# A change to a kernel

A Trainium2 kernel in Tile for eight cores. Each change is traced through the code before it is run; then its result is given, and at the end why.

## The inputs

From the reference program:

~~~python
D_MODEL = 1024
BATCH = 1
SEQ = 256
DEPTH = 1
DEC_BATCH = 1
DEC_SEQ = 2048
PAST_LEN = 256
GRID_W = 64
CONV_DIM = 512
CONV_WIDTH = 31
N_HEADS = 8
QK_NOPE = 64
QK_ROPE = 32
V_DIM = 64
Q_LORA = 256
KV_LORA = 128
N_EXPERTS = 16
EXPERT_FF = 512
EC_FACTOR = 2
ROPE_BASE = 10000.0
Q_BLOCK = 128
EPS = 1e-6
IN_SIZES = (2 * CONV_DIM, Q_LORA, KV_LORA, QK_ROPE, 2 * D_MODEL)
IN_COLS = sum(IN_SIZES)
IN_SPLITS = tuple(int(s) for s in np.cumsum(IN_SIZES)[:-1])
kernel_name = 'hybrid_conformer_mla_ec_moe_diffusion_step'
~~~

The reference program's inputs, by name, type and shape, before any split over the cores:

~~~text
x_prompt: bfloat16 [1, 256, 1024]
x_sample: bfloat16 [1, 2048, 1024]
cache_ckv: bfloat16 [1, 1, 256, 128]
cache_kpe: bfloat16 [1, 1, 256, 32]
c: bfloat16 [1, 1024]
c_ctx: bfloat16 [1024]
w_ada: bfloat16 [1, 1024, 6144]
b_ada: bfloat16 [1, 6144]
norm1: bfloat16 [1, 1024]
w_in: bfloat16 [1, 1024, 3488]
conv_dw: bfloat16 [1, 31, 512]
conv_dw_b: bfloat16 [1, 512]
conv_ln_g: bfloat16 [1, 512]
conv_ln_b: bfloat16 [1, 512]
w_conv_out: bfloat16 [1, 512, 1024]
q_norm: bfloat16 [1, 256]
w_qb: bfloat16 [1, 256, 768]
kv_norm: bfloat16 [1, 128]
w_kvb: bfloat16 [1, 128, 1024]
w_o_mla: bfloat16 [1, 512, 1024]
w_out: bfloat16 [1, 1024, 1024]
norm2: bfloat16 [1, 1024]
w_router: bfloat16 [1, 1024, 16]
w_e_gate: bfloat16 [1, 16, 1024, 512]
w_e_up: bfloat16 [1, 16, 1024, 512]
w_e_down: bfloat16 [1, 16, 512, 1024]
final_norm: bfloat16 [1024]
~~~

## The kernel

This version passes the check below. Parts that the changes do not touch are left out, as marked.

~~~python
import numpy as np
import ml_dtypes
import concourse.bass as bass
from concourse import mybir
F32 = mybir.dt.float32
F32R = mybir.dt.float32r
F16 = mybir.dt.float16
BF16 = mybir.dt.bfloat16
I32 = mybir.dt.int32
U32 = mybir.dt.uint32
AF = mybir.ActivationFunctionType
OP = mybir.AluOpType
AX = mybir.AxisListType
ALL = ("core_a", "core_b", "hbm")
GROUPS = [list(range(8))]
EPS = 1e-6
def input_shard_spec():
    return {
        "w_ada": (None, None, ALL),
        "b_ada": (None, ALL),
        "w_qb": (None, None, ALL),
        "w_kvb": (None, None, ALL),
        "w_e_gate": (None, ALL, None, None),
        "w_e_up": (None, ALL, None, None),
        "w_e_down": (None, ALL, None, None),
    }
def _tables():
    n, half = 2048, 16
    rows = n // 64
    r = np.repeat(np.arange(rows), 64).astype(np.float32)
    c = np.tile(np.arange(64), rows).astype(np.float32)
    fr = (10000.0 ** (-np.arange(0, half, 2, dtype=np.float32) / half)).astype(np.float32)
    ar, ac = r[:, None] * fr, c[:, None] * fr
    cos = np.concatenate([np.cos(ar), np.cos(ar), np.cos(ac), np.cos(ac)], 1).astype(np.float32)
    sin = np.concatenate([-np.sin(ar), np.sin(ar), -np.sin(ac), np.sin(ac)], 1).astype(np.float32)
    tok = np.concatenate([cos, sin], 1)
    return tok, np.ascontiguousarray(tok.T)
def kernel(tc, ins, outs, dbg=None):
    nc = tc.nc
    P = 128
# ... lines 41 to 64 left out
    NR = 4
# ... lines 66 to 69 left out
    caps = np.tile(np.array([256.0, 32.0], np.float32), (128, 1))
# ... lines 71 to 84 left out
    with es:
        const = es.enter_context(tc.tile_pool(name="const", bufs=1))
        dram = es.enter_context(tc.tile_pool(name="dram", bufs=1, space=bass.MemoryType.DRAM))
        ps = es.enter_context(tc.tile_pool(name="ps", bufs=4, space=bass.MemoryType.PSUM))
        wk = es.enter_context(tc.tile_pool(name="wk", bufs=2))
        arena = es.enter_context(tc.tile_pool(name="arena", bufs=1))
        def A(shape, dt, off, name):
            return arena.tile(shape, dt, name=name, offset=off)
        R2, R3, R4, R5, R6, R7, R8, R9, R10 = 55808, 88064, 103936, 112128, 122304, 135456, 144672, 149792, 157984
        def mmt(shape=None, dt=F32):
            return ps.tile(shape or [P, 512], dt, tag="mm", bufs=4, name="mmt")
        def dump(name, ap, eng=None):
            if dbg is not None and name in dbg:
                (eng or nc.sync).dma_start(dbg[name], ap)
        V, S, G, T = nc.vector, nc.scalar, nc.gpsimd, nc.tensor
        id32 = const.tile([P, P], F32, name="id32")
        id16 = const.tile([P, P], F16, name="id16")
        idbf = const.tile([P, P], BF16, name="idbf")
        vrows = const.tile([64, P], BF16, name="vrows")
# ... lines 104 to 108 left out
        wsrc = ins["w_ada"][0].rearrange("(k p) c -> p k c", p=P)
        wisrc = ins["w_in"][0].rearrange("(k p) c -> p k c", p=P)
        nc.sync.dma_start(vrows[0:8, :], ins["c"][0, :].rearrange("(k p) -> k p", p=P))
        nc.sync.dma_start(vrows[8:16, :], ins["c_ctx"][:].rearrange("(k p) -> k p", p=P))
        nc.scalar.dma_start(idbf[:], c_idbf[:, :])
        nc.sync.dma_start(vrows[16:24, :], ins["norm1"][0, :].rearrange("(k p) -> k p", p=P))
        nc.scalar.dma_start(vrows[24:30, :], ins["b_ada"][0, :].rearrange("(k p) -> k p", p=P))
        nc.gpsimd.dma_start(vrows[30:34, :], ins["conv_dw_b"][0, :].rearrange("(k p) -> k p", p=P))
        nc.gpsimd.dma_start(vrows[34:38, :], ins["conv_ln_g"][0, :].rearrange("(k p) -> k p", p=P))
        nc.gpsimd.dma_start(vrows[38:42, :], ins["conv_ln_b"][0, :].rearrange("(k p) -> k p", p=P))
        nc.gpsimd.dma_start(vrows[42:50, :], ins["norm2"][0, :].rearrange("(k p) -> k p", p=P))
        dwr = const.tile([31, 512], BF16, name="dwr")
        nc.gpsimd.dma_start(dwr[:], ins["conv_dw"][0])
        for k in range(0, 8, 2):
            (nc.sync if k % 4 == 0 else nc.scalar).dma_start(wada[:, k:k + 2, :], wsrc[:, k:k + 2, :])
        nc.sync.dma_start(xt[0:128, 1, :], x_s[0, bass.ds(pid * 256 + 66, 128), :])
        nc.sync.dma_start(xt[62:128, 0, :], x_s[0, bass.ds(pid * 256, 66), :])
        nc.sync.dma_start(xt[0:62, 2, :], x_s[0, bass.ds(pid * 256 + 194, 62), :])
        nc.sync.dma_start(xt[30:62, 0, :], x_p[0, bass.ds(pid * 32, 32), :])
        nc.sync.dma_start(xt[0:15, 0, :], x_p[0, bass.ds(left * 32 + 17, 15), :])
        nc.sync.dma_start(xt[15:30, 0, :], x_p[0, bass.ds(right * 32, 15), :])
        nc.sync.dma_start(xt[62:77, 2, :], x_s[0, bass.ds(left * 256 + 241, 15), :])
        nc.sync.dma_start(xt[77:92, 2, :], x_s[0, bass.ds(right * 256, 15), :])
        nc.sync.dma_start(id32[:], c_id32[:, :])
        nc.sync.dma_start(id16[:], c_id16[:, :])
        nc.sync.dma_start(winA[:, :, 1024:1440], wisrc[:, :, 1024:1440])
        qkg = const.tile([P, 384], BF16, name="qkg")
        nc.sync.dma_start(qkg[:, 0:256], ins["q_norm"][0:1, :].broadcast_to([P, 256]))
        nc.sync.dma_start(qkg[:, 256:384], ins["kv_norm"][0:1, :].broadcast_to([P, 128]))
        rtok = const.tile([P, 3, 64], F32, name="rtok")
        nc.sync.dma_start(rtok[:, 1:3, :], c_tok[bass.ds(pid * 256, 256), :].rearrange("(a p) f -> p a f", p=P))
        V.memset(rtok[:, 0, 0:32], 1.0)
        V.memset(rtok[:, 0, 32:64], 0.0)
        mask = const.tile([P, 2], F32, name="mask")
        nc.sync.dma_start(mask[:], c_msk[bass.ds(pid, 1), :, :].rearrange("o p t -> (o p) t"))
        wkv = const.tile([P, 128], BF16, name="wkv")
        nc.sync.dma_start(wkv[:], ins["w_kvb"][0])
        wqr = const.tile([P, 2, 96], BF16, name="wqr")
        nc.sync.dma_start(wqr[:], ins["w_qb"][0].rearrange("(k p) c -> p k c", p=P))
        cck = const.tile([P, 2, 128], BF16, name="cck")
        nc.sync.dma_start(cck[:], ins["cache_ckv"][0, 0].rearrange("(a p) f -> p a f", p=P))
        ckp = const.tile([P, 2, 32], BF16, name="ckp")
        nc.sync.dma_start(ckp[:], ins["cache_kpe"][0, 0].rearrange("(a p) f -> p a f", p=P))
        for h in range(2):
            nc.sync.dma_start(winA[:, :, 512 - 512 * h:1024 - 512 * h], wisrc[:, :, 512 - 512 * h:1024 - 512 * h])
        rfeat = A([P, 2048], F32, R9, "rfeat")
        nc.sync.dma_start(rfeat[64:128, :], c_feat[:, :])
        wco = A([P, 4, 1024], BF16, R4, "wco")
        for q4 in range(4):
            c0 = 1440 + q4 * 512
            nc.sync.dma_start(winG[:, :, c0 - 1440:c0 - 928], wisrc[:, :, c0:c0 + 512])
            if q4 == 1:
                nc.sync.dma_start(wco[:], ins["w_conv_out"][0].rearrange("(k p) c -> p k c", p=P))
        onesh = const.tile([P, P], F16, name="onesh")
        V.memset(onesh[:], 1.0 / 512)
        onesb = const.tile([P, P], BF16, name="onesb")
        V.memset(onesb[:], 1.0 / 512)
        epst = const.tile([P, 1], F32, name="epst")
        V.memset(epst[:], EPS)
        negh = const.tile([P, 4], F32, name="negh")
        V.memset(negh[:], -0.5)
        pv = mmt([P, 512], BF16)
        T.transpose(pv[:, 0:64], vrows[:], idbf[0:64, 0:64])
        vc = const.tile([P, 64], F32, name="vc")
        V.tensor_copy(vc[:], pv[:, 0:64])
        sg = wk.tile([P, 16], F32, name="sg")
        S.activation(sg[:], vc[:, 0:16], AF.Tanh, scale=0.5)
        sl = wk.tile([P, 16], F32, name="sl")
        V.scalar_tensor_tensor(sl[:], sg[:], 1.0, vc[:, 0:16], OP.add, OP.mult)
        V.tensor_scalar(sl[:], sl[:], 0.5, None, OP.mult)
        st = const.tile([P, 8, 4], F16, name="st")
        for w in range(2):
            V.tensor_copy(st[:, :, w], sl[:, w * 8:(w + 1) * 8])
            V.tensor_tensor(st[:, :, 2 + w], sl[:, w * 8:(w + 1) * 8], st[:, :, w], OP.subtract)
        pm = mmt([P, 512])
        for j in range(6):
            for k in range(8):
                T.matmul(pm[:, j * 4:j * 4 + 4], wada[:, k, j * 128:(j + 1) * 128], st[:, k, :], start=(k == 0), stop=(k == 7))
        mtmp = wk.tile([P, 6, 4], F32, name="mtmp")
        V.tensor_copy(mtmp[:].rearrange("p a b -> p (a b)"), pm[:, 0:24])
        mloc = const.tile([P, 6, 2], F32, name="mloc")
        V.tensor_tensor(mloc[:], mtmp[:, :, 0:2], mtmp[:, :, 2:4], OP.add)
        V.tensor_tensor(mloc[:], mloc[:], vc[:, 24:30].unsqueeze(2).to_broadcast([P, 6, 2]), OP.add)
        mall = const.tile([P, 8, 12], F32, name="mall")
        with tc.collective(replica_groups=GROUPS, shared_outs=[mall[:]], sems=1) as cc:
            (recv,) = cc.sems
            inc = cc.remote_dma_broadcast_einops(mall[:], mloc[:].rearrange("p a b -> p (a b)"), remote_sem=recv, repeat="R p f -> S p R f")
            cc.wait_inc(recv, inc, acquire=[mall[:]])
        ss = const.tile([P, 4], F32, name="ss")
        V.memset(ss[:], 1.0)
        rs = const.tile([P, 4], F32, name="rs")
        xT = A([P, 8, 348], F32, R2 + 18432, "xT")
        xs = [None] * 3
        for t in (1, 0, 2):
            n = 128 if t < 2 else 92
            junk = wk.tile([P, 1024], BF16, name="junk", bufs=1)
            S.activation(junk[0:n, :], xt[0:n, t, :], AF.Square, accum_out=ss[0:n, t:t + 1])
        G.tensor_scalar(rs[:], ss[:], 1.0 / 1024, EPS, OP.mult, OP.add)
        G.tensor_tensor(rs[:], rs[:], negh[:], OP.pow)
        for t in (1, 0, 2):
            n = 128 if t < 2 else 92
            xs[t] = A([P, 1024], F32, R2 + 6144 + t * 4096, f"xs{t}")
            V.tensor_scalar(xs[t][0:n, :], xt[0:n, t, :], rs[0:n, t:t + 1], None, OP.mult)
        for k in range(8):
            px = mmt()
            for t in range(3):
                n = 128 if t < 2 else 92
# ... lines 216 to 218 left out
        a1 = const.tile([P, 8, 2], F32, name="a1")
        V.scalar_tensor_tensor(a1[:], mv[:, 8:16, :], 1.0, vc[:, 16:24].unsqueeze(2).to_broadcast([P, 8, 2]), OP.add, OP.mult)
        sh1 = mv
        hh = A([P, 8, 348], F16, R5, "hh")
        hl = A([P, 8, 288], F16, R5 + 5568, "hl")
        for k in range(8):
            htmp = wk.tile([P, 288], F32, name="htmp")
# ... lines 226 to 230 left out
        for (a, m) in ((0, 0), (15, 1), (318, 0), (333, 1)):
            G.tensor_scalar(hh[:, :, a:a + 15], hh[:, :, a:a + 15], mask[:, m:m + 1], None, OP.mult)
        snd = A([P, 7, 288], F16, R10, "snd")
        G.memset(snd[:, 6, :], 0.0)
        TT = ((0, 32), (32, 128), (160, 128))
        kvout = const.tile([32, 160], BF16, name="kvout")
        qs = const.tile([P, 6], F32, name="qs")
        V.memset(qs[:], 1.0)
        qr = const.tile([P, 6], F32, name="qr")
        pqs = [ps.tile([P, 512], F32, tag=tg, bufs=2, name="pq") for tg in ("o", "o", "st")]
# ... lines 241 to 244 left out
        for t, (o, n) in enumerate(TT):
# ... lines 246 to 250 left out
            junk = wk.tile([P, 1024], BF16, name="junk", bufs=1)
# ... lines 252 to 254 left out
        for t, (o, n) in enumerate(TT):
# ... lines 256 to 264 left out
            ksw = wk.tile([P, 32], F32, name="ksw")
# ... lines 266 to 283 left out
            V.tensor_tensor(snd[96:128, 6, o:o + n], pt[0:32, 384:384 + n], snd[64:96, 6, o:o + n], OP.subtract)
        gat = A([P, 8, 7, 288], F16, R2, "gat")
        kvd = dram.tile([32, 8, 160], BF16, name="kvd")
        with tc.collective(replica_groups=GROUPS, shared_outs=[gat[:], kvd[:]], sems=2) as cc:
# ... lines 288 to 295 left out
        dwT = const.tile([P, 4, 32], BF16, name="dwT")
        V.tensor_scalar(dwT[:, :, 0:31], pdw[:, 0:128].rearrange("p (a b) -> p a b", a=4)[:, :, 0:31], 0.5, None, OP.mult)
        hgb = const.tile([P, 8], F32, name="hgb")
        V.tensor_scalar(hgb[:], vc[:, 34:42], 0.5, None, OP.mult)
        diags = []
        for ch in range(4):
            dg = A([P, 31, 128], BF16, (R3, R3 + 7936, R7, R3)[ch], f"diag{ch}")
            diags.append(dg)
            G.tensor_tensor(dg[:], idbf[:].unsqueeze(1).to_broadcast([P, 31, 128]), dwT[:, ch, 0:31].unsqueeze(2).to_broadcast([P, 31, 128]), OP.mult)
        vt = A([P, 4, 348], F16, R6, "vt")
        cv = A([P, 4, 288], F32, R6 + 2784, "cv")
        cvh = A([P, 4, 288], F16, R6 + 9696, "cvh")
        for ch in range(4):
            pb = mmt()
            for k in range(8):
                T.matmul(pb[:, 0:348], winA[:, k, 512 + ch * 128:640 + ch * 128], hh[:, k, :], start=(k == 0), stop=(k == 7))
            sgb = wk.tile([P, 348], F32, name="sgb", bufs=1)
# ... lines 313 to 318 left out
        def conv_taps():
            for ch in range(4):
                pc = ps.tile([P, 512], F32, tag="o", bufs=2, name="pc")
                for tap in range(31):
                    T.matmul(pc[:, 0:318], diags[ch][:, tap, :], vt[:, ch, tap:tap + 318], start=(tap == 0), stop=(tap == 30))
                    if tap % 4 == 3:
                        yield
                S.activation(cv[:, ch, 0:32], pc[:, 0:32], AF.Identity, bias=vc[:, 30 + ch:31 + ch])
                S.activation(cv[:, ch, 32:288], pc[:, 62:318], AF.Identity, bias=vc[:, 30 + ch:31 + ch])
                V.tensor_copy(cvh[:, ch, :], cv[:, ch, :])
                yield
        cs = A([P, 4, 288], F16, R6 + 9696, "cs")
        def conv_norm():
            pmu = mmt()
            for ch in range(4):
                T.matmul(pmu[:, 0:288], onesh[:], cvh[:, ch, :], start=(ch == 0), stop=(ch == 3))
            sqb = A([P, 4, 288], BF16, R6 + 7392, "sqb")
            V.tensor_tensor(cv[:], cv[:], pmu[:, 0:288].unsqueeze(1).to_broadcast([P, 4, 288]), OP.subtract)
            S.activation(sqb[:], cv[:], AF.Square)
            yield
            yield
            pva = mmt()
            for ch in range(4):
                T.matmul(pva[:, 0:288], onesb[:], sqb[:, ch, :], start=(ch == 0), stop=(ch == 3))
            lr = A([P, 288], F32, R6 + 12000, "lr")
            S.activation(lr[:], pva[:, 0:288], AF.Sqrt, bias=epst[:, 0:1])
            V.reciprocal(lr[:], lr[:])
            V.tensor_tensor(cv[:], cv[:], lr[:].unsqueeze(1).to_broadcast([P, 4, 288]), OP.mult)
            yield
            yield
            for ch in range(4):
                V.tensor_scalar(cv[:, ch, :], cv[:, ch, :], hgb[:, ch:ch + 1], hgb[:, 4 + ch:5 + ch], OP.mult, OP.add)
                S.activation(cs[:, ch, :], cv[:, ch, :], AF.Tanh)
                V.scalar_tensor_tensor(cs[:, ch, :], cs[:, ch, :], 1.0, cv[:, ch, :], OP.add, OP.mult)
            yield
        mrow = const.tile([P, 2, 48], F32, name="mrow")
        V.tensor_copy(mrow[:], mv.rearrange("p g w -> p w g"))
        t2 = wk.tile([P, 2, 8], F32, name="t2")
# ... lines 357 to 362 left out
        mr = const.tile([96, P], F32, name="mr")
        V.tensor_copy(mr[:], pr[0:96, 0:128])
        mr16 = const.tile([96, P], F16, name="mr16")
        V.tensor_copy(mr16[:], pr[0:96, 0:128])
        mdram = dram.tile([2, 48, P], F32, name="mdram")
        nc.sync.dma_start(mdram[:].rearrange("w g p -> (w g) p"), mr[:])
        mdram16 = dram.tile([2, 48, P], F16, name="mdram16")
        nc.sync.dma_start(mdram16[:].rearrange("w g p -> (w g) p"), mr16[:])
        wq = const.tile([P, 2, 128], BF16, name="wq")
# ... lines 372 to 374 left out
        KA = A([97, 2560], F32R, 0, "KA")
        QA = A([97, 2304], F32R, 10240, "QA")
        ckT = A([P, 256], BF16, 19456, "ckT")
        ckP = A([P, 2, 8, 32], F16, 19968, "ckP")
        VA = A([P, 20, 128], F16, R8, "VA")
        V.tensor_copy(KA[96:97, :], onesh[96:97, 0:1].to_broadcast([1, 2560]))
        V.tensor_scalar(KA[96:97, :], KA[96:97, :], 512.0, None, OP.mult)
        G.memset(VA[:, :, 64:128], 1.0)
        id32r = const.tile([P, P], F32R, name="id32r")
        V.tensor_copy(id32r[:], id32[:])
        one1 = const.tile([P, 1], F32, name="one1")
# ... lines 386 to 397 left out
        def cpr(h, a=0, n=256):
            return ckP[:, h, :, :].rearrange("p a b -> p (a b)")[:, a:a + n]
        QS = QA[:, 0:2048].rearrange("p (b r t) -> p r b t", b=4, r=8)
# ... lines 401 to 416 left out
        def build_q(m):
# ... lines 418 to 425 left out
            if m < 4:
                for r in range(2):
                    (S.copy if r else V.tensor_copy)(QS[0:64, 2 * m + r, :, :], pq[0:64, r * 256:r * 256 + 256].rearrange("p (b t) -> p b t", b=4))
                qm = wk.tile([P, 512], F32, name="qm", bufs=1)
# ... lines 430 to 435 left out
        def build_v(g):
# ... lines 437 to 448 left out
            V.tensor_copy(VA[:, g * 8:g * 8 + cnt, 0:64], pvv[:, 0:cnt * 64].rearrange("p (a b) -> p a b", a=cnt))
        cg = A([P, 8, 288], F16, R7, "cg")
        ga = A([P, 8, 288], F16, R7 + 4608, "ga")
        def gate(j):
            pg = mmt()
            for k in range(8):
                T.matmul(pg[:, 0:288], winG[:, k, j * 128:128 + j * 128], hh[:, k, 30:318], start=(k == 0), stop=(k == 7))
            S.activation((cg if j < 8 else ga)[:, j % 8, :], pg[:, 0:288], AF.Tanh, scale=0.5)
        def wco_unit(j):
            pg = mmt()
            for k in range(4):
                T.matmul(pg[:, 0:288], wco[:, k, j * 128:(j + 1) * 128], cs[:, k, :], start=(k == 0), stop=(k == 3))
            V.scalar_tensor_tensor(cg[:, j, :], cg[:, j, :], 1.0, pg[:, 0:288], OP.add, OP.mult)
        def kvq():
            for m in range(4):
                build_k(m)
                yield
                build_q(m)
                yield
            build_k(4)
            yield
            build_q(4)
            yield
            for m in range(3):
                build_v(m)
                yield
        def gates():
            for j in range(16):
                gate(j)
                yield
        def wcos():
            for j in range(8):
                wco_unit(j)
                yield
        def chain(*gens):
            for g in gens:
                yield from g
        def merge(*streams):
            live = [[g, n, 0] for g, n in streams]
            while live:
                st_ = min(live, key=lambda z: z[2] / z[1])
                try:
                    next(st_[0])
                    st_[2] += 1
                except StopIteration:
                    live.remove(st_)
        def view(t_, a, t):
            o, n = TT[t]
            return t_[:, a * o:a * o + a * n].rearrange("p (a f) -> p a f", a=a)
        def pass1(b):
            tiles = range(16, 18) if b == 4 else range(4 * b, 4 * b + 4)
            keysets = [(2304, 256)] if b == 4 else [(i * 512, 512 if i < 4 else 256) for i in range(5)]
            for z in tiles:
                mx = wk.tile([P, 5], F32, name="mx", bufs=3)
                for i, (k0, n) in enumerate(keysets):
                    p1 = mmt()
                    T.matmul(p1[:, 0:n], QA[0:96, z * 128:z * 128 + 128], KA[0:96, k0:k0 + n], start=True, stop=True)
                    V.tensor_reduce(mx[:, i:i + 1], p1[:, 0:n], AX.X, OP.max)
                    yield
                V.tensor_reduce(Z[:, z, 96:97], mx[:, 0:len(keysets)], AX.X, OP.max, negate=True)
            n = 128 * len(tiles)
            pz = mmt()
            for i, z in enumerate(tiles):
                T.matmul(pz[0:97, i * 128:(i + 1) * 128], Z[:, z, :], id16[:], start=True, stop=True)
            S.copy(QA[96:97, b * 512:b * 512 + n], pz[96:97, 0:n])
            yield
        def pass2(b, odst):
            chunks = range(18, 20) if b == 4 else range(18)
            n = 256 if b == 4 else 512
            po = ps.tile([P, 512], F32, tag="o", bufs=2, name="po")
            pend = []
            def pv(last):
                ch, pe, first = pend.pop(0)
                T.matmul(po[:, 0:n], VA[:, ch, :], pe[:, 0:n], start=first, stop=last)
            for i, ch in enumerate(chunks):
                pS = ps.tile([P, 512], F32, tag="st", bufs=2, name="pS")
                T.matmul(pS[:, 0:n], KA[:, ch * 128:(ch + 1) * 128], QA[:, b * 512:b * 512 + n], start=True, stop=True)
                pe = wk.tile([P, 512], F16, name="pe", bufs=4)
# ... lines 527 to 533 left out
            srow = wk.tile([65, 512], F32, name="srow", bufs=1)
# ... lines 535 to 539 left out
            rc4 = wk.tile([P, 4], F32, name="rc4")
            V.reciprocal(rc4[:, 0:nq], pr_[:, 0:nq])
            rrep = wk.tile([P, 4, 64], F32R, name="rrep", bufs=1)
            V.tensor_copy(rrep[:, 0:nq, :], rc4[:, 0:nq].unsqueeze(2).to_broadcast([P, nq, 64]))
            yield
            pb_ = mmt()
            for i in range(nq):
                T.matmul(pb_[0:64, i * 128:(i + 1) * 128], rrep[:, i, :], id32r[:], start=True, stop=True)
            rc = wk.tile([64, 512], F32, name="rc", bufs=1)
# ... lines 549 to 551 left out
        def exchange_o(t):
            src, dst = view(osb, 8, t), view(oal, 8, t)
            with tc.collective(replica_groups=GROUPS, shared_outs=[dst], sems=1) as cc:
                (s0,) = cc.sems
                inc = cc.remote_dma_broadcast_einops(dst, src, remote_sem=s0, rearrange="R p S f -> S p R f")
                cc.wait_inc(s0, inc, acquire=[dst])
        def tail(t):
            o, n = TT[t]
            w = 1 if t == 0 else 0
            o8, o4 = view(oal, 8, t), view(oap, 4, t)
            o8 = o8.rearrange("p (k two) f -> p two k f", two=2)
            V.tensor_copy(o4[0:64], o8[:, 0])
            V.tensor_copy(o4[64:128], o8[:, 1])
            for g in range(2):
# ... lines 566 to 569 left out
                aog = wk.tile([P, 4, 128], F32, name="aog", bufs=1)
                p3 = pa[:].rearrange("p (b c) -> p b c", b=4)[:, :, 0:n]
                V.scalar_tensor_tensor(aog[:, :, 0:n], ga[:, 4 * g:4 * g + 4, o:o + n], 1.0, p3, OP.add, OP.mult)
                V.tensor_tensor(mix[:, 4 * g:4 * g + 4, o:o + n], aog[:, :, 0:n], cg[:, 4 * g:4 * g + 4, o:o + n], OP.add)
                yield
            for hf in range(2):
                po = mmt()
                for k in range(8):
                    T.matmul(po[0:n, :], mix[:, k, o:o + n], wout[:, k, hf * 512:(hf + 1) * 512], start=(k == 0), stop=(k == 7))
                c = slice(hf * 512, (hf + 1) * 512)
                V.tensor_tensor(x2[0:n, t, c], po[0:n, :], rowv["g1", w][0:n, c], OP.mult)
                (G if hf == 0 else V).tensor_tensor(x2[0:n, t, c], x2[0:n, t, c], xm[0:n, t, c], OP.add)
                yield
            junk = wk.tile([P, 1024], BF16, name="junk", bufs=1)
            S.activation(junk[0:n, :], x2[0:n, t, :], AF.Square, accum_out=s2[0:n, t:t + 1])
            G.tensor_scalar(r2[0:n, t:t + 1], s2[0:n, t:t + 1], 1.0 / 1024, EPS, OP.mult, OP.add)
            G.tensor_tensor(r2[0:n, t:t + 1], r2[0:n, t:t + 1], negh[0:n, 0:1], OP.pow)
            h2 = A([P, 1024], F32, 47616, f"h2_{t}")
            for hf in range(2):
                c = slice(hf * 512, (hf + 1) * 512)
                V.scalar_tensor_tensor(h2[0:n, c], x2[0:n, t, c], r2[0:n, t:t + 1], rowv["A2", w][0:n, c], OP.mult, OP.mult)
                (G if hf == 0 else V).tensor_tensor(h2[0:n, c], h2[0:n, c], rowv["B2", w][0:n, c], OP.add)
            h2b = wk.tile([P, 1024], BF16, name="h2b", tag="b2k")
            S.copy(h2b[0:n, :], h2[0:n, :])
            nc.sync.dma_start(h2d_in[t][:, :], h2b[0:n, :])
            h2T = A([P, 8, 128], F32, 47616 + 4096, f"h2T{t}")
            for g in (1, 0):
                ph = mmt()
                for b in range(4):
                    T.transpose(ph[:, b * 128:b * 128 + n], h2[0:n, (g * 4 + b) * 128:(g * 4 + b + 1) * 128], id32[0:n, 0:n])
                p3 = ph[:].rearrange("p (b c) -> p b c", b=4)[:, :, 0:n]
                (S.copy if g else V.tensor_copy)(h2T[:, g * 4:g * 4 + 4, 0:n], p3)
                yield
            pl = mmt()
            for k in (4, 5, 6, 7, 0, 1, 2, 3):
                T.matmul(pl[0:n, 0:16], h2T[:, k, 0:n], wr32[:, k, :], start=(k == 4), stop=(k == 3))
            yield
            nm = wk.tile([P, 2], F32, name="nm")
            V.tensor_reduce(nm[0:n, 0:1], pl[0:n, 0:16], AX.X, OP.max, negate=True)
            ex = wk.tile([P, 16], F32, name="ex")
            S.activation(ex[0:n, :], pl[0:n, 0:16], AF.Exp, bias=nm[0:n, 0:1], accum_out=nm[0:n, 1:2])
            V.reciprocal(nm[0:n, 1:2], nm[0:n, 1:2])
            V.tensor_scalar(ex[0:n, :], ex[0:n, :], nm[0:n, 1:2], None, OP.mult)
            ex3 = wk.tile([P, 16, 3], BF16, name="ex3")
            for i in range(3):
                V.tensor_copy(ex3[0:n, :, i], ex[0:n, :])
                if i < 2:
                    V.tensor_tensor(ex[0:n, :], ex[0:n, :], ex3[0:n, :, i], OP.subtract)
            yield
            pt = mmt([P, 1024], BF16)
            T.transpose(pt[0:48, 0:n], ex3[0:n, :, :].rearrange("p a b -> p (a b)"), idbf[0:n, 0:n])
            V.tensor_copy(affT[:, o:o + n], pt[0:48, 0:n])
            yield
        def gather_h2(t):
            n = TT[t][1]
            dst = h2d[HB[t]:HB[t] + 8 * n, :]
            with tc.collective(replica_groups=GROUPS, shared_outs=[dst], sems=1) as cc:
                (s0,) = cc.sems
                inc = cc.remote_dma_broadcast_einops(dst, h2d_in[t][:, :], remote_sem=s0, repeat="R t d -> S (R t) d")
                cc.wait_inc(s0, inc, acquire=[dst])
        def ov(t, b):
            return view(osb, 8, t) if t == 0 else view(osb, 8, t)[:, :, (b % 2) * 64:(b % 2) * 64 + 64]
        def run(g):
            for _ in g:
                pass
        def rest(t):
            yield from tail(t)
            gather_h2(t)
            yield
        taps = conv_taps()
        for _ in range(17):
            next(taps)
        merge((taps, 17), (kvq(), 13))
        Z = A([P, 18, 97], F16, R3 + 12288, "Z")
        G.memset(Z[:], 0.0)
        merge((chain(conv_norm(), gates(), wcos()), 29), (chain(pass1(4), pass1(0)), 24))
        lp = es.enter_context(tc.tile_pool(name="lp", bufs=1))
        wo = A([P, 4, 1024], BF16, R2, "wo")
        nc.sync.dma_start(wo[:], ins["w_o_mla"][0].rearrange("(k p) c -> p k c", p=P))
        wout = A([P, 8, 1024], BF16, R2 + 8192, "wout")
        nc.sync.dma_start(wout[:], ins["w_out"][0].rearrange("(k p) c -> p k c", p=P))
        xm = A([P, 3, 1024], BF16, R2 + 24576, "xm")
        nc.sync.dma_start(xm[0:32, 0, :], x_p[0, bass.ds(pid * 32, 32), :])
        nc.sync.dma_start(xm[:, 1:3, :], x_s[0, bass.ds(pid * 256, 256), :].rearrange("(a p) f -> p a f", p=P))
        wr = lp.tile([P, 8, 16], BF16, name="wr")
        nc.sync.dma_start(wr[:], ins["w_router"][0].rearrange("(k p) c -> p k c", p=P))
        wr32 = lp.tile([P, 8, 16], F32, name="wr32")
        G.tensor_copy(wr32[:], wr[:])
        rowv = {}
        for (nm, g0, dt, off) in (("g1", 16, F16, R4 + 16384), ("A2", 32, F32, R4), ("B2", 24, F32, R4 + 8192), ("g2", 40, F16, R4 + 20480)):
            for w in range(2):
                sz = 4096 if dt == F32 else 2048
                rt_ = A([P, 1024], dt, off + w * sz, f"{nm}{w}")
                rowv[nm, w] = rt_
                src = (mdram if dt == F32 else mdram16)[w:w + 1, g0:g0 + 8, :].rearrange("w g p -> w (g p)")
                nc.sync.dma_start(rt_[:], src.broadcast_to([P, 1024]))
        triT = lp.tile([P, 384], BF16, name="triT")
        nc.sync.dma_start(triT[:], c_tri[:, :])
        selT = lp.tile([P, 256], F32, name="selT")
        nc.sync.dma_start(selT[:], c_sel[:, :])
        bselT = lp.tile([6, 130], BF16, name="bselT")
        nc.sync.dma_start(bselT[:], c_bsel[:, :])
        pstT = lp.tile([P, NR], I32, name="pstT")
        nc.sync.dma_start(pstT[:], c_pst[:, :])
        capT = lp.tile([P, 2], F32, name="capT")
        nc.sync.dma_start(capT[:], c_caps[:, :])
        payT = lp.tile([P, 18, 2, 4], F16, name="payT")
        payS = lp.tile([P, 18, 2], F16, name="payS")
        nc.sync.dma_start(payS[:].rearrange("p a b -> p (a b)"), c_pay[:, :])
        for e in range(2):
            G.tensor_copy(payT[:, :, e, 0:2], payS[:])
        iot = lp.tile([P, 256], F16, name="iot")
        G.iota(iot[:], [[1, 256]], base=0, channel_multiplier=0, allow_small_or_imprecise_dtypes=True)
        part = dram.tile([2304, 1024], BF16, name="part")
        zt = A([P, 1024], BF16, R6 + 10816, "zt")
        G.memset(zt[:], 0.0)
        nc.sync.dma_start(part[:].rearrange("(a p) d -> p a d", p=P), zt[:].unsqueeze(1).to_broadcast([P, 18, 1024]))
        we = []
        def load_w(e, which):
            off = ((23040, 31232, 39424), (47616, 0, 8192))[e][which]
            nm = ("w_e_gate", "w_e_up", "w_e_down")[which]
            t_ = A([P, 8, 512] if which < 2 else [P, 4, 1024], BF16, off, f"we{e}{which}")
            nc.sync.dma_start(t_[:], ins[nm][0, e].rearrange("(k p) c -> p k c", p=P))
            return t_
        we.append([load_w(0, i) for i in range(3)])
        fnb = A([P, 1024], BF16, R6 + 10816, "fnb")
        nc.sync.dma_start(fnb[:], ins["final_norm"][:].unsqueeze(0).broadcast_to([P, 1024]))
        osb = A([64, 8 * 288], F16, R9, "osb")
        oal = A([64, 8 * 288], F16, R9 + 4608, "oal")
        oap = A([P, 4 * 288], F16, R9 + 9216, "oap")
        mix = A([P, 8, 288], F16, R4 + 24576, "mix")
        x2 = A([P, 3, 1024], F32, R3, "x2")
        s2 = lp.tile([P, 4], F32, name="s2")
        V.memset(s2[:], 1.0)
        r2 = lp.tile([P, 4], F32, name="r2")
        h2d_in = [dram.tile([n, 1024], BF16, name=f"h2d_in{t}") for t, (o, n) in enumerate(TT)]
        h2d = dram.tile([2304, 1024], BF16, name="h2d")
        HB = (0, 256, 1280)
        affT = lp.tile([48, 288], BF16, name="affT")
        merge((chain(pass2(4, ov(0, 4)), pass2(0, ov(1, 0))), 26), (pass1(1), 21))
        exchange_o(0)
        merge((pass2(1, ov(1, 1)), 21), (pass1(2), 21))
        exchange_o(1)
        merge((pass2(2, ov(2, 2)), 21), (pass1(3), 21), (rest(0), 12))
        merge((pass2(3, ov(2, 3)), 21), (rest(1), 12))
        exchange_o(2)
        run(tail(2))
        we.append([load_w(1, i) for i in range(3)])
        nc.sync.dma_start(outs[2][0, 0].rearrange("(r t) f -> t r f", r=8), kvd[:, :, 0:128])
        nc.sync.dma_start(outs[3][0, 0].rearrange("(r t) f -> t r f", r=8), kvd[:, :, 128:160])
        dump("x2", x2[:])
        af = lp.tile([6, 8, 288], BF16, name="af")
        with tc.collective(replica_groups=GROUPS, shared_outs=[af[:], h2d[HB[2]:2304, :]], sems=2) as cc:
            s0, s1 = cc.sems
            i0 = cc.remote_dma_broadcast_einops(af[:], affT[:], remote_sem=s0, rearrange="R (S a) f -> S a R f")
            i1 = cc.remote_dma_broadcast_einops(h2d[HB[2]:2304, :], h2d_in[2][:, :], remote_sem=s1, repeat="R t d -> S (R t) d")
            cc.wait_inc(s0, i0, acquire=[af[:]])
            cc.wait_inc(s1, i1, acquire=[h2d[HB[2]:2304, :]])
        afb = A([P, 8, 288], F32, R2, "afb")
        for r in range(8):
            pb = mmt()
            T.matmul(pb[:, 0:288], bselT[:, 0:128], af[:, r, :], start=True, stop=True)
            (V.tensor_copy if r % 2 else S.copy)(afb[:, r, :], pb[:, 0:288])
        pk = mmt()
        afp = lp.tile([6, 256], BF16, name="afp")
        G.tensor_copy(afp[:].rearrange("p (r t) -> p r t", r=8), af[:, :, 0:32])
        for ch in range(18):
            if ch < 16:
                src = af[:, ch // 2, 32 + (ch % 2) * 128:160 + (ch % 2) * 128]
            else:
                src = afp[:, (ch - 16) * 128:(ch - 15) * 128]
            T.matmul(pk[:, ch * 2:ch * 2 + 2], src, bselT[:, 128:130], start=True, stop=True)
        afk = lp.tile([P, 18, 2], F32, name="afk")
        V.tensor_copy(afk[:].rearrange("p a b -> p (a b)"), pk[:, 0:36])
        lo = lp.tile([P, 2], I32, name="lo")
        V.memset(lo[:], 0)
        cj = A([P, 8, 256], BF16, R2 + 25600, "cj")
        for i in range(NR):
            th = wk.tile([P, 2], I32, name="th")
            V.tensor_tensor(th[:], lo[:], pstT[:, i:i + 1].to_broadcast([P, 2]), OP.add)
            thf = th[:].bitcast(F32)
            cnt = wk.tile([P, 2], F32, name="cnt")
            V.tensor_scalar(cj[:], afb[:, :, 32:288], thf[:, 0:1], None, OP.is_ge, OP.add, accum_out=cnt[:, 0:1])
            V.tensor_scalar(cj[:, :, 0:32], afb[:, :, 0:32], thf[:, 1:2], None, OP.is_ge, OP.add, accum_out=cnt[:, 1:2])
            se = wk.tile([P, 2], BF16, name="se")
# ... lines 755 to 757 left out
            dl = wk.tile([P, 2], I32, name="dl")
# ... lines 759 to 763 left out
        thr = lp.tile([P, 2, 2], F32, name="thr")
        V.tensor_copy(thr[:].rearrange("p a b -> p (a b)"), pth[:, 0:4])
        mk = lp.tile([P, 18, 2], BF16, name="mk")
        V.tensor_tensor(mk[:, 0:16, :], afk[:, 0:16, :], thr[:, :, 0].unsqueeze(1).to_broadcast([P, 16, 2]), OP.is_ge)
        V.tensor_tensor(mk[:, 16:18, :], afk[:, 16:18, :], thr[:, :, 1].unsqueeze(1).to_broadcast([P, 2, 2]), OP.is_ge)
        exc = lp.tile([P, 18, 2], BF16, name="exc")
        V.memset(exc[:], 0.0)
        ca = wk.tile([P, 16, 2], F32, name="ca")
        V.tensor_copy(ca[:], mk[:, 0:16, :])
        for sft in (1, 2, 4, 8):
            cb = wk.tile([P, 16, 2], F32, name="cb")
            V.tensor_copy(cb[:, 0:sft, :], ca[:, 0:sft, :])
            V.tensor_tensor(cb[:, sft:16, :], ca[:, sft:16, :], ca[:, 0:16 - sft, :], OP.add)
            ca = cb
        V.tensor_copy(exc[:, 1:16, :], ca[:, 0:15, :])
        V.tensor_copy(exc[:, 17, :], mk[:, 16, :])
        pp = mmt()
        T.matmul(pp[:, 0:36], triT[:, 0:128], mk[:].rearrange("p a b -> p (a b)"), start=True, stop=False)
        T.matmul(pp[:, 0:36], triT[:, 128:256], exc[:].rearrange("p a b -> p (a b)"), start=False, stop=True)
        pos = lp.tile([P, 18, 2], F32, name="pos")
        pf = pos[:].rearrange("p a b -> p (a b)")
        V.tensor_scalar(pf, pp[:, 0:36], 1.0, None, OP.add)
        V.tensor_tensor(pos[:], pos[:], mk[:], OP.mult)
        V.tensor_scalar(pf, pf, -1.0, None, OP.add)
        V.tensor_copy(payT[:, :, :, 2], afk[:])
        V.tensor_tensor(payT[:, :, :, 3], afk[:], payT[:, :, :, 2], OP.subtract)
        pidx = mmt()
        for e in range(2):
            oh = A([P, 16, 256], F16, R2 + 9216 + e * 8192, f"oh{e}")
            for ch in range(16):
                V.tensor_scalar(oh[:, ch, :], iot[:], pos[:, ch, e:e + 1], None, OP.is_equal)
            for hf in range(2):
                g = e * 2 + hf
                for ch in range(16):
                    T.matmul(pidx[:, g * 4:g * 4 + 4], oh[:, ch, hf * 128:(hf + 1) * 128], payT[:, ch, e, :], start=(ch == 0), stop=(ch == 15))
        pidx2 = mmt()
        for e in range(2):
            ohp = lp.tile([P, 2, 32], F16, name="ohp", tag=f"ohp{e}")
            for ch in range(2):
                V.tensor_scalar(ohp[:, ch, :], iot[:, 0:32], pos[:, 16 + ch, e:e + 1], None, OP.is_equal)
            for ch in range(2):
                T.matmul(pidx2[0:32, e * 4:e * 4 + 4], ohp[:, ch, :], payT[:, 16 + ch, e, :], start=(ch == 0), stop=(ch == 1))
        ix = lp.tile([P, 6, 4], F32, name="ix")
        V.memset(ix[:], 0.0)
        V.tensor_copy(ix[:, 0:4, :].rearrange("p a b -> p (a b)"), pidx[:, 0:16])
        V.tensor_copy(ix[0:32, 4:6, :].rearrange("p a b -> p (a b)"), pidx2[0:32, 0:8])
        idx = lp.tile([P, 6], I32, name="idx")
        V.scalar_tensor_tensor(idx[:], ix[:, :, 0], 64.0, ix[:, :, 1], OP.mult, OP.add)
        val = lp.tile([P, 6], F32, name="val")
        V.tensor_tensor(val[:], ix[:, :, 2], ix[:, :, 3], OP.add)
        dump("idx", idx[:])
        dump("val", val[:])
        for e in range(2):
            wg_, wu_, wd_ = we[e]
            xgT = A([P, 8, 288], BF16, R7 + e * 4608, f"xgT{e}")
            groups = [(2 * e, 128, 0), (2 * e + 1, 128, 128), (4 + e, 32, 256)]
            for (g, n, c0) in groups:
                xg = A([P, 1024], BF16, R9 + g * 2048, f"xg{g}")
                nc.gpsimd.indirect_dma_start(out=xg[0:n, :], out_offset=None, in_=h2d[:], in_offset=bass.IndirectOffsetOnAxis(ap=idx[0:n, g:g + 1].bitcast(U32), axis=0))
                for hb in range(2):
                    px = mmt([P, 1024], BF16)
                    for b in range(4):
                        T.transpose(px[:, b * 128:b * 128 + n], xg[0:n, (hb * 4 + b) * 128:(hb * 4 + b + 1) * 128], idbf[0:n, 0:n])
                    p3 = px[:, 0:512].rearrange("p (b c) -> p b c", b=4)[:, :, 0:n]
                    (V.tensor_copy if hb else S.copy)(xgT[:, hb * 4:hb * 4 + 4, c0:c0 + n], p3)
            ac = A([P, 4, 288], BF16, R8 + e * 2304, f"ac{e}")
            for j in range(4):
                pg = mmt()
                pu = mmt()
                for k in range(8):
                    T.matmul(pg[:, 0:288], wg_[:, k, j * 128:(j + 1) * 128], xgT[:, k, :], start=(k == 0), stop=(k == 7))
                for k in range(8):
                    T.matmul(pu[:, 0:288], wu_[:, k, j * 128:(j + 1) * 128], xgT[:, k, :], start=(k == 0), stop=(k == 7))
                sl_ = wk.tile([P, 288], F32, name="sl_")
                S.activation(sl_[:], pg[:, 0:288], AF.Silu)
                V.tensor_tensor(ac[:, j, :], sl_[:], pu[:, 0:288], OP.mult)
            for (g, n, c0) in groups:
                ysb = A([P, 1024], BF16, R4 + g * 2048, f"ysb{g}")
                for hf in range(2):
                    py = mmt()
                    for k in range(4):
                        T.matmul(py[0:n, :], ac[:, k, c0:c0 + n], wd_[:, k, hf * 512:(hf + 1) * 512], start=(k == 0), stop=(k == 3))
                    if hf:
                        V.tensor_scalar(ysb[0:n, 512:1024], py[0:n, :], val[0:n, g:g + 1], None, OP.mult)
                    else:
                        S.activation(ysb[0:n, 0:512], py[0:n, :], AF.Copy, scale=val[0:n, g:g + 1])
                nc.gpsimd.indirect_dma_start(out=part[:], out_offset=bass.IndirectOffsetOnAxis(ap=idx[0:n, g:g + 1].bitcast(U32), axis=0), in_=ysb[0:n, :], in_offset=None, compute_op=(OP.add if e == 1 else OP.bypass))
        s3 = lp.tile([P, 6], F32, name="s3")
        ORD = (1, 2, 0)
        recv = [A([P, 8, 1024], BF16, (65536, 16384, 32768)[t], f"recv{t}") for t in range(3)]
        ye = [A([P, 8, 1024], BF16, (R7, 49152, 0)[t], f"ye{t}") for t in range(3)]
        nn = [TT[t][1] for t in range(3)]
        shared = [recv[t][0:nn[t]] for t in ORD] + [ye[t][0:nn[t]] for t in ORD]
        with tc.collective(replica_groups=GROUPS, shared_outs=shared, sems=6) as cc:
            inc = [None] * 6
            for t in ORD:
                src = part[HB[t]:HB[t] + 8 * nn[t], :]
                inc[t] = cc.remote_dma_broadcast_einops(recv[t][0:nn[t]], src, remote_sem=cc.sems[t], rearrange="R (S t) d -> S t R d")
            for t in ORD:
                o, n = TT[t]
                w = 1 if t == 0 else 0
                cc.wait_inc(cc.sems[t], inc[t], acquire=[recv[t][0:n]])
                tm = A([P, 1024], F32, (R4 + 24576, R9 + 2048, R9 + 6144)[t], f"tm{t}")
                yo = A([P, 1024], BF16, (81920, R4 + 12288, R4 + 14336)[t], f"yo{t}")
                junk = wk.tile([P, 1024], BF16, name="junk", bufs=1)
                for hf in range(2):
                    c = slice(hf * 512, (hf + 1) * 512)
                    pc = mmt()
                    for r in range(8):
                        T.matmul(pc[0:n, :], idbf[0:n, 0:n], recv[t][0:n, r, c], start=(r == 0), stop=(r == 7))
                    V.tensor_tensor(tm[0:n, c], pc[0:n, :], rowv["g2", w][0:n, c], OP.mult)
                    V.tensor_tensor(tm[0:n, c], tm[0:n, c], x2[0:n, t, c], OP.add)
                    S.activation(junk[0:n, c], tm[0:n, c], AF.Square, accum_out=s3[0:n, 2 * t + hf:2 * t + hf + 1])
                rr = wk.tile([P, 1], F32, name="rr")
                V.tensor_tensor(rr[0:n, :], s3[0:n, 2 * t:2 * t + 1], s3[0:n, 2 * t + 1:2 * t + 2], OP.add)
                S.activation(rr[0:n, :], rr[0:n, :], AF.Sqrt, scale=1.0 / 1024, bias=epst[0:n, 0:1])
                V.reciprocal(rr[0:n, :], rr[0:n, :])
                V.tensor_tensor(tm[0:n, 0:512], tm[0:n, 0:512], fnb[0:n, 0:512], OP.mult)
                S.activation(yo[0:n, 0:512], tm[0:n, 0:512], AF.Copy, scale=rr[0:n, 0:1])
                V.scalar_tensor_tensor(yo[0:n, 512:1024], tm[0:n, 512:1024], rr[0:n, 0:1], fnb[0:n, 512:1024], OP.mult, OP.mult)
                inc[3 + t] = cc.remote_dma_broadcast_einops(ye[t][0:n], yo[0:n, :], remote_sem=cc.sems[3 + t], repeat="R t d -> S t R d")
            for t in ORD:
                cc.wait_inc(cc.sems[3 + t], inc[3 + t], acquire=[ye[t][0:nn[t]]])
                if t == 0:
                    nc.sync.dma_start(outs[0][0].rearrange("(r t) d -> t r d", r=8), ye[0][0:32])
                else:
                    dst = outs[1][0].rearrange("(r t) d -> t r d", r=8)[(t - 1) * 128:t * 128]
                    nc.sync.dma_start(dst[:, 0:4], ye[t][:, 0:4])
                    nc.scalar.dma_start(dst[:, 4:8], ye[t][:, 4:8])
~~~

## The check

Each version is built for the chip and then run in the instruction-level simulator with its race detector on. The run must end, and the outputs must be finite and agree with the reference within bounds. A version can fail by a data race, a semaphore race, a deadlock, NaN or inf, wrong values, a read of memory that it has not written, or a refusal by the build. The simulator fills memory that was never written with NaN and refuses most reads of bytes that still belong to an earlier tile. Tile gives a tile its slot at its first write; tiles of one tag take their slots in the order in which the code first writes them, while other ready work may be reordered; a deadlock over slots is found when the kernel is built. The race detector takes semaphore waits and drains, with what follows from them, as order. Queue order serves between TensorE's matmuls and transposes, except in the row-tile case below; on another engine it does not order a compute instruction's write after an earlier compute instruction's read, whatever the distance. It also counts as data races, when nothing orders them, two engines on one PSUM bank and 32-partition quadrant, reads included; two matmuls from different row tiles of one tiling mode into one bank and quadrant; and two Pool instructions in which different Q7 cores both read or both write the same 16 partitions, the cores being counted from each operand's start partition. A wait on an engine's compute instruction covers its earlier compute instructions. Most reads of SBUF or PSUM bytes last written under another tensor's name are refused, padding included.

## Change 1, to the kernel above

~~~diff
--- before.py
+++ after.py
@@ -159,6 +159,10 @@
             nc.sync.dma_start(winG[:, :, c0 - 1440:c0 - 928], wisrc[:, :, c0:c0 + 512])
             if q4 == 1:
                 nc.sync.dma_start(wco[:], ins["w_conv_out"][0].rearrange("(k p) c -> p k c", p=P))
+        part = dram.tile([2304, 1024], BF16, name="part")
+        zt = const.tile([P, 512], BF16, name="zt")
+        V.memset(zt[:], 0.0)
+        nc.sync.dma_start(part[:].rearrange("(p a) (b d) -> p (a b) d", p=P, b=2), zt[:].unsqueeze(1).to_broadcast([P, 36, 512]))
         onesh = const.tile([P, P], F16, name="onesh")
         V.memset(onesh[:], 1.0 / 512)
         onesb = const.tile([P, P], BF16, name="onesb")
@@ -640,9 +644,6 @@
         for _ in range(17):
             next(taps)
         merge((taps, 17), (kvq(), 13))
-        Z = A([P, 18, 97], F16, R3 + 12288, "Z")
-        G.memset(Z[:], 0.0)
-        merge((chain(conv_norm(), gates(), wcos()), 29), (chain(pass1(4), pass1(0)), 24))
         lp = es.enter_context(tc.tile_pool(name="lp", bufs=1))
         wo = A([P, 4, 1024], BF16, R2, "wo")
         nc.sync.dma_start(wo[:], ins["w_o_mla"][0].rearrange("(k p) c -> p k c", p=P))
@@ -656,7 +657,7 @@
         wr32 = lp.tile([P, 8, 16], F32, name="wr32")
         G.tensor_copy(wr32[:], wr[:])
         rowv = {}
-        for (nm, g0, dt, off) in (("g1", 16, F16, R4 + 16384), ("A2", 32, F32, R4), ("B2", 24, F32, R4 + 8192), ("g2", 40, F16, R4 + 20480)):
+        for (nm, g0, dt, off) in (("g1", 16, F16, R3 + 8192), ("A2", 32, F32, R9), ("B2", 24, F32, R3), ("g2", 40, F16, R9 + 8192)):
             for w in range(2):
                 sz = 4096 if dt == F32 else 2048
                 rt_ = A([P, 1024], dt, off + w * sz, f"{nm}{w}")
@@ -680,10 +681,9 @@
             G.tensor_copy(payT[:, :, e, 0:2], payS[:])
         iot = lp.tile([P, 256], F16, name="iot")
         G.iota(iot[:], [[1, 256]], base=0, channel_multiplier=0, allow_small_or_imprecise_dtypes=True)
-        part = dram.tile([2304, 1024], BF16, name="part")
-        zt = A([P, 1024], BF16, R6 + 10816, "zt")
-        G.memset(zt[:], 0.0)
-        nc.sync.dma_start(part[:].rearrange("(a p) d -> p a d", p=P), zt[:].unsqueeze(1).to_broadcast([P, 18, 1024]))
+        Z = A([P, 18, 97], F16, R3 + 12288, "Z")
+        G.memset(Z[:], 0.0)
+        merge((chain(conv_norm(), gates(), wcos()), 29), (chain(pass1(4), pass1(0)), 24))
         we = []
         def load_w(e, which):
             off = ((23040, 31232, 39424), (47616, 0, 8192))[e][which]
@@ -692,13 +692,13 @@
             nc.sync.dma_start(t_[:], ins[nm][0, e].rearrange("(k p) c -> p k c", p=P))
             return t_
         we.append([load_w(0, i) for i in range(3)])
-        fnb = A([P, 1024], BF16, R6 + 10816, "fnb")
+        fnb = A([P, 1024], BF16, R4 + 28672, "fnb")
         nc.sync.dma_start(fnb[:], ins["final_norm"][:].unsqueeze(0).broadcast_to([P, 1024]))
-        osb = A([64, 8 * 288], F16, R9, "osb")
-        oal = A([64, 8 * 288], F16, R9 + 4608, "oal")
-        oap = A([P, 4 * 288], F16, R9 + 9216, "oap")
-        mix = A([P, 8, 288], F16, R4 + 24576, "mix")
-        x2 = A([P, 3, 1024], F32, R3, "x2")
+        osb = A([64, 8 * 288], F16, R4 + 12288, "osb")
+        oal = A([64, 8 * 288], F16, R4 + 16896, "oal")
+        oap = A([P, 4 * 288], F16, R4 + 21504, "oap")
+        mix = A([P, 8, 288], F16, R4 + 23808, "mix")
+        x2 = A([P, 3, 1024], F32, R4, "x2")
         s2 = lp.tile([P, 4], F32, name="s2")
         V.memset(s2[:], 1.0)
         r2 = lp.tile([P, 4], F32, name="r2")
@@ -818,7 +818,7 @@
             xgT = A([P, 8, 288], BF16, R7 + e * 4608, f"xgT{e}")
             groups = [(2 * e, 128, 0), (2 * e + 1, 128, 128), (4 + e, 32, 256)]
             for (g, n, c0) in groups:
-                xg = A([P, 1024], BF16, R9 + g * 2048, f"xg{g}")
+                xg = A([P, 1024], BF16, R4 + 12288 + g * 2048, f"xg{g}")
                 nc.gpsimd.indirect_dma_start(out=xg[0:n, :], out_offset=None, in_=h2d[:], in_offset=bass.IndirectOffsetOnAxis(ap=idx[0:n, g:g + 1].bitcast(U32), axis=0))
                 for hb in range(2):
                     px = mmt([P, 1024], BF16)
@@ -838,7 +838,7 @@
                 S.activation(sl_[:], pg[:, 0:288], AF.Silu)
                 V.tensor_tensor(ac[:, j, :], sl_[:], pu[:, 0:288], OP.mult)
             for (g, n, c0) in groups:
-                ysb = A([P, 1024], BF16, R4 + g * 2048, f"ysb{g}")
+                ysb = A([P, 1024], BF16, R3 + g * 2048, f"ysb{g}")
                 for hf in range(2):
                     py = mmt()
                     for k in range(4):
@@ -851,7 +851,7 @@
         s3 = lp.tile([P, 6], F32, name="s3")
         ORD = (1, 2, 0)
         recv = [A([P, 8, 1024], BF16, (65536, 16384, 32768)[t], f"recv{t}") for t in range(3)]
-        ye = [A([P, 8, 1024], BF16, (R7, 49152, 0)[t], f"ye{t}") for t in range(3)]
+        ye = [A([P, 8, 1024], BF16, (R4 + 12288, 49152, 0)[t], f"ye{t}") for t in range(3)]
         nn = [TT[t][1] for t in range(3)]
         shared = [recv[t][0:nn[t]] for t in ORD] + [ye[t][0:nn[t]] for t in ORD]
         with tc.collective(replica_groups=GROUPS, shared_outs=shared, sems=6) as cc:
@@ -863,8 +863,8 @@
                 o, n = TT[t]
                 w = 1 if t == 0 else 0
                 cc.wait_inc(cc.sems[t], inc[t], acquire=[recv[t][0:n]])
-                tm = A([P, 1024], F32, (R4 + 24576, R9 + 2048, R9 + 6144)[t], f"tm{t}")
-                yo = A([P, 1024], BF16, (81920, R4 + 12288, R4 + 14336)[t], f"yo{t}")
+                tm = A([P, 1024], F32, (R3, R9, R9 + 4096)[t], f"tm{t}")
+                yo = A([P, 1024], BF16, (81920, R3 + 4096, R3 + 6144)[t], f"yo{t}")
                 junk = wk.tile([P, 1024], BF16, name="junk", bufs=1)
                 for hf in range(2):
                     c = slice(hf * 512, (hf + 1) * 512)
~~~

### Trace

1. The diff, hunk by hunk.
 - Early setup: `part` (DRAM, 2304×1024) is created here. A const tile `zt` [128,512] BF16 (1024 bytes) is memset on VectorE, and one sync DMA zeroes `part`.
 - The `Z` block and its `merge(conv_norm, gates, wcos | pass1(4), pass1(0))` leave their place and return after `G.iota`.
 - `rowv`: B2 to R3, g1 to R3+8192, A2 to R9, g2 to R9+8192.
 - The old `part`/`zt` block is removed.
 - `fnb` to R4+28672; osb, oal, oap, mix, x2 into R4.
 - `xg` to R4+12288+g·2048; `ysb` to R3+g·2048.
 - `ye0` to R4+12288; `tm` and `yo` into R3 and R9.

2. Zeroing view. `"(p a) (b d) -> p (a b) d", p=P, b=2` gives a=18, d=512. Row step is 1024 elements and b step is 512, so (a b) merges into step 512, count 36. That names 128·36·512 = 2,359,296 elements, which equals 2304·1024, each once. The source is `zt[:].unsqueeze(1).to_broadcast([P, 36, 512])`, the same shape; a source may repeat. The write precedes both scatters by hundreds of lines, and all three name the tile `part`, so Tile orders them. The e=1 `OP.add` still finds rows that are zero or written by e=0.

3. `zt` writer: `V.memset(zt[:], 0.0)` fills all 512 columns before the DMA reads them. VectorE may write BF16 to SBUF. The tile is in `const`, so no arena bytes are shared.

4. Space. Growth is `zt`'s 1024 bytes per partition. The arena's highest visible end was xg5: R9+10240+2048 = 162080. It is now g2: R9+8192+4096 = 162080, the same. The total over the const, wk and lp tiles is not formed here.

5. Does any DMA moved above the merge overwrite bytes the merge still reads? First R2: wo 55808–64000, wout 64000–80384, xm 80384–86528. The earlier occupant is gat (55808–88064). The merge reads hh, winG, wco, cvh, cv, QA, KA, Z and id16, none of them in R2. gat feeds the K/Q/V builders, whose bodies are partly left out, but every one is exhausted in `merge((taps, 17), (kvq(), 13))`, ahead of the new loads. Tile's release of gat orders them.

6. R3: B2 88064–96256, g1 96256–100352, Z 100352–103844, R4 at 103936. Earlier occupants are diag0, diag1 and diag3. Are the taps finished? `conv_taps` yields at taps 3, 7, …, 27 (7 times) plus once per channel: 8·4 = 32. Seventeen are taken by `next`, and the merge runs to StopIteration. All diag matmuls therefore come first in program order, and B2, g1 and Z are mutually disjoint.

7. R9: A2 149792–157984 lies exactly over rfeat. g2 157984–162080 lies over snd (to 162016). rfeat's readers are not among the printed lines of conv_norm, gates, wcos or pass1; the builders are exhausted already. snd was sent in the gather collective, earlier still. rowv's sources `mdram` and `mdram16` are written before kvq, so the early read has its data.

8. Does anything placed before the merge hit wco (R4–R5), hh (R5), cv/cvh/cs/lr (R6) or cg/ga (R7)? The moved block now has no R4–R7 tile: the old A2 at R4 and the old zt at R6+10816 are gone. That closes the main danger of moving the merge.

9. After the merge, the R4 map relative to R4: x2 0–12288; osb 12288–16896 (8·288·2 = 4608); oal 16896–21504; oap 21504–23808; mix 23808–28416; fnb 28672–30720, absolute 132608–134656, below R7 = 135456. Underneath are wco, hh, hl, vt, cv, sqb, cvh/cs and lr. Their last readers are `gate`, `wco_unit` and conv_norm, all inside the merge. fnb's load follows the merge and overlaps cs and lr; Tile waits for their release. cg and ga at R7 stay intact for tail.

10. Is there a later reader of an overwritten `rowv`? ysb g=0..5 covers R3 to R3+12288, which is B2 and g1. Their readers are only in `tail` (`rowv["B2", w]`, `rowv["g1", w]`), and `run(tail(2))` precedes the expert loop. A2's last reader is there too. g2 is read at the end: `tm[0:n, c], pc[0:n, :], rowv["g2", w]`. tm1 is R9–R9+4096 and tm2 R9+4096–R9+8192, ending where g2 begins. g2 survives.

11. xg by group: g=0 at R4+12288, g=3 at R4+18432, g=5 at R4+22528–24576. These cover osb, oal, oap and the first 768 bytes of mix. The last readers are exchange_o(2) and the tail(2) matmul with `mix[:, k, o:o + n]`; both come earlier. x2 ends at R4+12288, so it keeps its data for the final add. The gather writes `xg[0:n, :]` and the transposes read the same rows, so no unwritten byte is read.

12. ye0: 116224 + 16384 = 132608, exactly fnb's start. fnb is still read in the loop over ORD, so the end was added up: no overlap, and x2 ends at its beginning. Could another core's write land on ye0 while xg is still read here? ye0 is in `shared_outs` at the entry of the collective, where the old ye0 at R7 stood over xgT and ac in the same way. Tile must release the earlier tiles (xg, mix) before it hands out those bytes.

13. tm0 R3–R3+4096, yo1 R3+4096–6144, yo2 R3+6144–8192: they cover ysb0..ysb3, whose scatter DMAs write `part`, which the first broadcasts read. A release of ysb waits for nothing inside the collective, so no cycle arises. tm0, yo1 and yo2 are disjoint; yo0 at 81920–83968 begins where recv0 ends and is unchanged.

14. Queues and slots. The moved `G.memset(Z[:], 0.0)` now follows `G.iota` and the payT copies on Pool; all start at partition 0, so each core keeps its own 16 partitions. The block hoisted over the merge uses neither PSUM nor `wk`, so the order of tags mm, mx and st is unchanged. The sync DMA for wo may wait for gat, but the merge contains no DMA, so nothing needed for gat's release stands behind it. Removing the old `G.memset(zt)` takes away only that tile's own wait.

15. Closures: `pass1` uses Z, which is assigned before the merge runs. `load_w` and `tail` bind their own nm, off and w where they use them, and `gate` uses none of the three, so the rowv loop's leftovers do no harm. `rowv`, `wout` and `xm` are defined before `rest(0)`.

16. Weighing. No overlap or missing writer was found, and values depend on the same data. The riskiest new access is A2's early load over rfeat; `merge((taps, 17), (kvq(), 13))` ahead of it closes that. The tightest fits, ye0 against fnb and tm2 against g2, meet end to end. What remains is 1 KiB more of SBUF and the omitted lines. The forecast is a pass.

Verdict before the run: it passes the check (chance of passing: 86 in 100).

### Result

The version passed the check.

## Why change 1 passed

A near version deadlocked:

~~~text
concourse.bass_interp.DeadlockException: Deadlock detected!
Tile tm1_3020 (needed by I-3032, InstTensorTensor from kernel.py::874) is waiting for a slot of tag 'offset=149792 bytes=4096 bufs=1 align_bytes=32' of pool 'arena' (bufs=1); live tiles on the bytes of that tag's free slots: ye0_3011.
If tiles on the same bytes must be live at the same time, give one of them other bytes, for example with offset= or a larger ring window.
Core 0, ins I-3033, InstTensorTensor from kernel.py::875 deadlocked waiting for instruction I-3032, InstTensorTensor from kernel.py::874 to complete in instruction I-3033
[cut]
~~~

From that version to this one:

~~~diff
--- before.py
+++ after.py
@@ -693,5 +693,5 @@
             return t_
         we.append([load_w(0, i) for i in range(3)])
-        fnb = A([P, 1024], BF16, R4 + 28416, "fnb")
+        fnb = A([P, 1024], BF16, R4 + 28672, "fnb")
         nc.sync.dma_start(fnb[:], ins["final_norm"][:].unsqueeze(0).broadcast_to([P, 1024]))
         osb = A([64, 8 * 288], F16, R4 + 12288, "osb")
@@ -852,5 +852,5 @@
         ORD = (1, 2, 0)
         recv = [A([P, 8, 1024], BF16, (65536, 16384, 32768)[t], f"recv{t}") for t in range(3)]
-        ye = [A([P, 8, 1024], BF16, (R7, 49152, 0)[t], f"ye{t}") for t in range(3)]
+        ye = [A([P, 8, 1024], BF16, (R4 + 12288, 49152, 0)[t], f"ye{t}") for t in range(3)]
         nn = [TT[t][1] for t in range(3)]
         shared = [recv[t][0:nn[t]] for t in ORD] + [ye[t][0:nn[t]] for t in ORD]
~~~

The place that could most easily have broken is the final collective, where `ye0`, `tm`, `yo` and `fnb` must be live together. `ye0` stands in `shared`, so it holds its bytes until the last DMA from `ye[0][0:32]` to `outs[0]`. That read comes after this core's own send of `yo0` into `ye0`, and `yo0` is made from `tm0` and `rr`, whose squares write `junk` (`bufs=1`), a tag whose slot goes in code order, after the ones of `tm1` in `ORD`.

In the near version `ye0` lay at R7: 135456 to 151840. `tm1` lay at R9, 149792 to 153888, an overlap of 2048 bytes. The message says exactly this: `tm1_3020` waits for the slot at `offset=149792`, held by `ye0_3011`. `tm1` waited for a release that needs work behind `tm1` itself.

In the kernel before the change, `tm1` at `R9 + 2048` began at 151840, the very end of `ye0`.

Here `(R4 + 12288, 49152, 0)` puts `ye0` at 116224 to 132608, clear of R9. `fnb`, read in the same loop, had to leave `R4 + 28416` = 132352, where 256 bytes would have overlapped `ye0`; `R4 + 28672` starts it at 132608. Moving `ye0` alone was not run.

The rule, from the message: tiles live at the same time need different bytes.

On a chip. No chip run of this version is shown, and a pass in the simulator leaves that open.

The trace in hindsight. Step 12 decided it: 116224 + 16384 = 132608, `fnb`'s start, with `x2` ending where `ye0` begins. Step 16 repeats that fit. No step puts `tm1` against `ye0`, the pair that deadlocked nearby, though step 12's range already excludes it.

Step 9 is false where it says of `vt` and the others "Their last readers are `gate`, `wco_unit` and conv_norm, all inside the merge": `vt` is last read on the printed lines by the matmul in `conv_taps`, with `vt[:, ch, tap:tap + 318]`, exhausted in the earlier merge. Those three do not read `hl` either; no printed line does. Step 11 names the last readers of `osb` and `mix` only: `oal` is last read by the `V.tensor_copy` lines into `o4` in `tail(2)`, which also come before the expert loop.

Step 5 on `winG`'s place and step 7 on how `snd` was sent rested on left-out lines. The pass settles for the build and simulator the doubts over space and the tight fits.

To carry over. When tiles at fixed offsets are moved, add up the byte range of each receive buffer held through a collective and compare it with every work tile first written between the opening of the collective and that buffer's last read. Where that read depends on the tile's work, an overlap is a slot cycle, not a mere delay.
